# A change to a kernel

A Trainium2 kernel in Tile. Each change is traced through the code before it is run; then its result is given, and at the end why.

## The inputs

From the reference program:

~~~python
D_MODEL = 1024
BATCH = 1
SEQ = 512
DEPTH = 2
GRID_W = 64
CTX_LEN = 256
HEAD_DIM = 64
BRANCH_W = D_MODEL // 2
MIX_W = 2 * BRANCH_W
NA_HEADS = BRANCH_W // HEAD_DIM
NA_WIN_ROWS = 8
NA_WIN_COLS = 16
GQA_HEADS = BRANCH_W // HEAD_DIM
GQA_KV_HEADS = 2
GQA_GROUP = GQA_HEADS // GQA_KV_HEADS
GQA_KV_W = GQA_KV_HEADS * HEAD_DIM
ROPE_THETA = 10000.0
ROPE_FREQS = HEAD_DIM // 4
Q_BLOCK = 128
RWKV_HEADS = BRANCH_W // HEAD_DIM
DECAY_LORA = 32
ICLR_LORA = 32
HY_WIDTH = BRANCH_W
HY_ORDER = 2
HY_POS_BANDS = 16
HY_POS_DIM = 1 + 2 * HY_POS_BANDS
HY_FILTER_HIDDEN = 64
HY_DECAY_TARGET = 1e-2
HY_FAST_DECAY_PCT = 0.3
HY_SLOW_DECAY_PCT = 1.5
NORM_EPS = 1e-6
RWKV_GN_EPS = 64e-5
N_ATTN_LAYERS = (DEPTH + 1) // 2
N_REC_LAYERS = DEPTH // 2
ATTN_SPLITS = (BRANCH_W, BRANCH_W, BRANCH_W, BRANCH_W, BRANCH_W, GQA_KV_W, GQA_KV_W, BRANCH_W)
ATTN_IN = 6 * BRANCH_W + 2 * GQA_KV_W
RWKV_SHIFT_W = 3 * BRANCH_W + 2 * DECAY_LORA + 2 * ICLR_LORA
DEPTH_2 = 1
N_MEM = 256
def setup_inputs(seed=0):
    out = dict(first_inputs(seed))
    for name, value in second_inputs(seed + 1).items():
        if name != "x":
            out[name + "_2"] = value
    return out
def setup_inputs(seed=0):
    import zlib
    import numpy as np
    out = dict(_drawn_inputs(seed))
    spreads = {}
    factors = {'gqa_q_gain': 5.488,
     'gqa_k_gain': 5.287,
     'rwkv_gn_w': 3.266,
     'rwkv_gn_b': 2.762,
     'ffn1_pre_norm_2': 3.41,
     'ffn1_post_norm_2': 4.354,
     'cmp_pos_k_2': 64.0,
     'dn_out_norm_2': 35.923,
     'mem_norm_2': 8.0,
     'mix_post_norm_2': 10.984,
     'ffn2_pre_norm_2': 19.877,
     'ffn2_post_norm_2': 34.564,
     'cmp_pos_v_2': 8.0,
     'cmp_k_w1_2': 7.744,
     'cmp_k_w2_2': 7.523,
     'cmp_v_w1_2': 2.852,
     'rel_bias_2': 6.023}
    for name, (base, spread) in spreads.items():
        noise = np.random.default_rng([zlib.crc32(name.encode()), seed]).standard_normal(out[name].shape)
        drawn = base * np.exp(spread * noise) if base else spread * noise
        out[name] = jnp.asarray(drawn.astype(out[name].dtype))
    for name, factor in factors.items():
        out[name] = (out[name] * factor).astype(out[name].dtype)
    return out
~~~

## The kernel

This version passes the check below. Parts that the changes do not touch are left out, as marked.

~~~python
import itertools
import math
from contextlib import ExitStack, contextmanager
import numpy as np
import concourse.bass as bass
import concourse.tile as tile
from concourse import mybir
F32 = mybir.dt.float32
F32R = mybir.dt.float32r
AF = mybir.ActivationFunctionType
OP = mybir.AluOpType
AX = mybir.AxisListType
PSUM = bass.MemoryType.PSUM
D = 1024
S = 512
CTX = 256
# ... lines 17 to 23 left out
        self.tiles = tiles
# ... lines 25 to 30 left out
        self.tiles = tiles
# ... lines 32 to 38 left out
class Base:
    def __init__(self, tc, es):
        self.tc, self.nc = tc, tc.nc
        nc = self.nc
        P = lambda **kw: es.enter_context(tc.tile_pool(**kw))
        self.const = P(name="const", bufs=1)
        self.small = P(name="small", bufs=4)
        self.ident = self.const.tile([128, 128], F32, name="ident")
        nc.gpsimd.memset(self.ident, 0.0)
        nc.gpsimd.affine_select(self.ident, self.ident, pattern=[[-1, 128]],
                                compare_op=OP.not_equal, fill=1.0, base=0,
                                channel_multiplier=1)
# ... lines 51 to 53 left out
    def weights(self, raw=3, hi=2, lo=2, side="left", size=1024, eng=None):
        P = lambda **kw: self.tc.tile_pool(side=side, **kw)
# ... lines 56 to 64 left out
    def psum(self, cols=512, tag="mm", parts=128):
        pool = getattr(self, tag)
        return pool.tile([parts, cols], F32, name=tag, padded_shape=[128, 512])
# ... lines 68 to 86 left out
    def rstd(self, ss, n, eps, scale=1.0):
# ... lines 88 to 153 left out
class Norm:
# ... lines 155 to 160 left out
    def scale(self, i, x):
# ... lines 162 to 169 left out
def ffn(b, norm, x, w_gate, w_up, w_down, post, done_cb):
    nc, tc = b.nc, b.tc
    FF = 2816
    with ExitStack() as es:
        P = lambda **kw: es.enter_context(tc.tile_pool(**kw))
# ... lines 175 to 239 left out
class Adaln:
# ... lines 241 to 246 left out
        nc.scalar.activation(th, ccols, AF.Tanh, scale=0.5)
# ... lines 248 to 262 left out
        row = pool.tile([128, 512], F32, name="xt", bufs=2)
        nc.vector.tensor_copy(row, p)
        return row
    def modulation(self, pool, place, gcol, A, B, tags, halves=(0, 1)):
        b, nc = self.b, self.b.nc
        for n in [n for h in halves for n in (h, 2 + h)]:
# ... lines 269 to 272 left out
            pv = p.rearrange("p (q j) -> p j q", j=2)
            bv = self.bcol[:, None, 4 * n:4 * n + 4].to_broadcast([128, 2, 4])
            qs = slice(4 * (n % 2), 4 * (n % 2) + 4)
# ... lines 276 to 300 left out
class Softmax:
    def __init__(self, b, work, tags=("mm", "tr"), bufs=3):
        self.b, self.work, self.tags, self.bufs = b, work, tags, bufs
    def probs(self, q, pieces, total, ri=None):
# ... lines 305 to 313 left out
        for j, (k, bias) in enumerate(pieces):
# ... lines 315 to 323 left out
            if bias is None:
# ... lines 325 to 328 left out
                src.append((p, off, m))
            else:
                cut = lambda a: a.rearrange("p (x k) -> p x k", k=bias.shape[2])
                nc.vector.tensor_tensor_reduce(cut(s[:, off:off + m]), cut(p), bias, 1.0, NEG, OP.add, OP.max, mx[:, j:j + 1])
                src.append((s[:, off:off + m], off, m))
# ... lines 334 to 346 left out
    def transpose(self, p, dst, nk):
        b, nc = self.b, self.b.nc
        g = 0
        turn = 0
        while g < nk:
            m = min(3 if nk == 6 else 4, nk - g)
            t = b.psum(m * 128, self.tags[1])
            for j in range(m):
                nc.tensor.transpose(t[:, j * 128:j * 128 + 128], p[:, (g + j) * 128:(g + j) * 128 + 128], b.ident)
            tv = t.rearrange("p (a b) -> p a b", a=m)
            if turn % 2:
                nc.vector.tensor_copy(dst[:, g:g + m], tv)
            else:
                nc.scalar.activation(dst[:, g:g + m], tv, AF.Copy)
            turn += 1
            g += m
# ... lines 363 to 371 left out
def gemm_T(b, w, c0, ncols, hh, hl, segs, evac, first=False, mid=None, pre=None, step=256):
    KT = hh.shape[1]
    todo = []
    for c in range(0, ncols, step):
        n = min(step, ncols - c)
        nj = n // 128
        ps = {}
# ... lines 379 to 388 left out
        def part(kb, wb, s, o, t, ps=ps, nj=nj):
# ... lines 390 to 398 left out
        if mid:
# ... lines 400 to 404 left out
            todo.append((c, nj, ps, half))
            continue
        for kb in range(0, KT // q, 2):
            wb = [block(x, c, n) for x in range(kb, min(kb + 2, KT // q))]
            if first and c == 0:
# ... lines 410 to 421 left out
    for c, nj, ps, half in todo:
# ... lines 423 to 445 left out
        ps = []
# ... lines 447 to 457 left out
def silu2(b, work, dst, p):
# ... lines 459 to 461 left out
    nc.scalar.activation(th, p, AF.Tanh, scale=0.5)
    if dst is None:
        dst = th
    nc.vector.scalar_tensor_tensor(dst, th, 1.0, p, op0=OP.add, op1=OP.mult)
    return dst
def attn_layer(b, I, A, B, gates, modulate, consts, open_x, fill_a, fill_b):
    nc, tc = b.nc, b.tc
    T = S + CTX
# ... lines 470 to 485 left out
    def put(dst, f):
        def evac(j, ps):
            for s, (o, t, _) in enumerate(segs):
                f(dst[:, j, o:o + t], ps[s])
        return evac
    with b.banks(mm=4, tr=2, ac=2), tc.tile_pool(name="attn_h", bufs=1, side="right") as hp, \
# ... lines 492 to 499 left out
        def half(h):
            for k in range(4 * h, 4 * h + 4):
                for s, (o, t, _) in enumerate(segs):
                    x, ts = xT[h][:, k % 4, o:o + t], slice(o, o + t)
                    m, a = A[:, s, k:k + 1], B[:, s, k:k + 1]
                    nc.scalar.activation(hh[:, k, ts], x, AF.Identity, scale=m, bias=a)
                    nc.vector.tensor_scalar(x, x, m, a, op0=OP.mult, op1=OP.add)
                    nc.vector.tensor_sub(hl[:, k, ts], x, hh[:, k, ts].bitcast(F32))
        modulate(work, place, ("tr", "tr"), 0)
        pre = [b.wblock(w_in[0:512, c:c + 256], 4, 256, parts=places[c // 256]) for c in (0, 256)]
        half(0)
        modulate(work, place, ("tr", "tr"), 1)
        def queries(j, ps):
            d = qaT[:, j]
            by = lambda x, how: x.rearrange(f"p ({how}) -> p r b c", b=4, c=16)
            nc.scalar.activation(by(d[:, 0:S], "b c r"), by(ps[0], "r b c"), AF.Copy, scale=0.125)
            nc.scalar.activation(d[:, S:T], ps[1], AF.Copy, scale=0.125)
# ... lines 517 to 531 left out
        for j in range(2):
            for cs in range(2):
                g = gain[:, j + 2 * cs]
                nc.vector.tensor_tensor(rope[:, j, cs], rope[:, j, cs], g[:, None, :].to_broadcast([128, 4, 64]), op=OP.mult)
        gemm_T(b, w_in, 512, 512, hh, hl, segs, put(kaT, lambda d, p: nc.scalar.activation(d, p, AF.Copy)))
        def values(j, ps):
            v = vT[:, j]
            grid = lambda x: x.rearrange("p (r c) -> p r c", c=64)
            by = lambda x: grid(x)[:, :, 8:56].rearrange("p r (g c) -> p g r c", c=8)
            nc.scalar.activation(v[:, 128:512].rearrange("p (g r c) -> p g r c", g=6, r=8), by(ps[0]), AF.Copy)
# ... lines 542 to 544 left out
        def turn_v(j):
            v = vT[:, j]
            for i, n in ((0, 4), (4, 2)):
                p = b.psum(n * 128, "tr")
                for m in range(n):
                    nc.tensor.transpose(p[:, m * 128:m * 128 + 128], v[:, (i + m) * 128:(i + m) * 128 + 128], b.ident)
# ... lines 551 to 557 left out
        def qk(c, i, p):
# ... lines 559 to 571 left out
            nc.vector.tensor_tensor(hv(q), hv(q), r[:, :, None].to_broadcast([128, nh, 64]), op=OP.mult)
# ... lines 573 to 576 left out
            else:
                yo = y[:, 0:2].bitcast(F32)
                ex = lambda a: a[:, :, None, :].to_broadcast([128, nh, 2, 64])
            if i < 4:
                qs = q.rearrange("p (h a s f) -> p h a s f", h=nh, a=2, s=2)
                ts = t.rearrange("p (h a s f) -> p h a s f", h=nh, a=2, s=2)
                sn = rope[:, j, 1, i].rearrange("p (a s f) -> p a s f", a=2, s=2)
                for s in range(2):
                    nc.vector.tensor_tensor(ts[:, :, :, s], qs[:, :, :, 1 - s],
                                            sn[:, None, :, s].to_broadcast([128, nh, 2, 16]), op=OP.mult)
                nc.vector.tensor_tensor(y1, y1, rope[:, j, 0, i][:, None, :].to_broadcast([128, nh, 64]), op=OP.mult)
                nc.vector.tensor_tensor(yo, ex(y1), ex(hv(t)), op=OP.add)
            else:
                nc.vector.tensor_tensor(yo, ex(hv(q)), ex(gain[:, j][:, None, :].to_broadcast([128, nh, 64])), op=OP.mult)
# ... lines 591 to 593 left out
            todo.append((c, i, y))
            if c:
                turn(*todo.pop(0))
        def turn(c, i, y):
            n = 4 if c < 2 else 2
            tp = b.psum(n * 128, "tr")
            for m in range(n):
                nc.tensor.transpose(tp[:, m * 128:m * 128 + 128], y[:, m].bitcast(F32).rearrange("p h d -> p (h d)"), b.ident)
# ... lines 602 to 618 left out
    def open_o():
        op = PL(name="attn_o", bufs=1)
        o_hi.append(op.tile([128, 4, T], F32R, name="oh"))
        o_lo.append(op.tile([128, 4, T], F32R, name="ol"))
    open_o()
    def attend(sm, pr, qT, kT, v, g2, okt):
        for qg in range(3):
            lat = qg < 2
            nk = 6 if lat else 2
            kt0 = 0 if lat else 4
            pT = sm.work.tile([128, 2, nk, 256], F32, name="pT", padded_shape=[128, 2, 6, 256])
            ri = sm.work.tile([128, 2, 2], F32, name="ri2")
            for p in range(2):
                keys = lambda a, e: [k[:, a:e] for k in kT(p)]
                for i in range(2):
                    t = qg * 2 + i
                    q = qT(p)[:, t * 128:t * 128 + 128]
                    pp = sm.probs(q, [(keys(0 if lat else 512, 768), None)], nk * 128, ri[:, i, p:p + 1])
# ... lines 637 to 643 left out
    def gated(sm, o, ri, g2, hi, lo):
        rp = b.psum(256, sm.tags[1])
        rb = sm.work.tile([128, 4, 64], F32, name="ot")
        nc.gpsimd.tensor_scalar(rb, ri.rearrange("q i p -> q (i p)")[:, :, None].to_broadcast([128, 4, 64]), 1.0, 0.0,
                                op0=OP.mult, op1=OP.add)
        for i in range(2):
            nc.tensor.transpose(rp[:, i * 128:i * 128 + 128],
                                rb[:, 2 * i:2 * i + 2].rearrange("q p d -> q (p d)"), b.ident)
# ... lines 652 to 656 left out
    def attend_na(sm, pr, E):
# ... lines 658 to 696 left out
        for qg in range(3):
            lat = qg < 2
            nk = 4 if lat else 2
            pT = sm.work.tile([128, 2, 4, 256], F32, name="pT")
            ri = sm.work.tile([128, 2, 2], F32, name="ri2")
            for x in range(2):
                i = 2 * qg + x
                ps, m = scores(i)
                at = [0, m - 384] if lat else []
                at += [m - 256, m - 128]
                for p in range(2):
                    s = probs(ps[p], m, i, 2 * pr + p, ri[:, x, p:p + 1])
                    t = b.psum(512, "tr")
                    for j, a in enumerate(at):
                        nc.tensor.transpose(t[:, j * 128:j * 128 + 128], s[:, a:a + 128], b.ident)
# ... lines 712 to 714 left out
                    if lat:
                        nc.vector.tensor_copy(pT[:, p, 2:4, xs], tv[:, 2:4])
            o = b.psum(256, "ac")
            for x in range(2):
                i, xs = 2 * qg + x, slice(128 * x, 128 * x + 128)
                tiles = [(4, slice(0, 128)), (5, slice(0, 128))]
                if lat:
# ... lines 722 to 729 left out
            if lat:
# ... lines 731 to 734 left out
    with b.banks(mm=4, tr=2, ac=1, fx=1), tc.tile_pool(name="na_e", bufs=1, side="right") as ep, \
# ... lines 736 to 738 left out
        for pr in range(4):
# ... lines 740 to 744 left out
    with b.banks(mm2=2, tr=2, ac=1, fx=1), ExitStack() as es, tc.tile_pool(name="gq_w", bufs=2, side="right") as work:
        sm = Softmax(b, work, ("mm2", "tr"), 5)
        for pr in range(4):
# ... lines 748 to 756 left out
    def evac(c, i, p):
        cs = slice(c * 256, c * 256 + 256)
        lat = i < 4
        src = I["x"] if lat else I["ctx"]
        r = (i if lat else i - 4) * 128
        xr, t = next(xrs), next(ts)
        nc.gpsimd.dma_start(xr, src[r:r + 128, cs])
        nc.vector.tensor_mul(t, p, gates[:, 0 if lat else 1, cs])
        nc.vector.tensor_add(x1[:, i, cs], t, xr)
        if lat and "x1_dram" in I:
# ... lines 767 to 770 left out
def head_scale(b, work, sq, nt, n, eps, tags=("ac", "tr")):
    nc = b.nc
    p = b.psum(nt * 8, tags[0])
    for pr in range(4):
# ... lines 775 to 788 left out
    for g in range(0, nt, 4):
        m = min(4, nt - g)
        t = b.psum(m * 128, tags[1])
        for i in range(m):
            nc.tensor.transpose(t[0:8, i * 128:i * 128 + 128], ss[:, (g + i) * 8:(g + i) * 8 + 8], b.ident)
        nc.scalar.activation(rows[:, g * 128:(g + m) * 128], t[0:8], AF.Copy)
    return rows
class RecIn:
    def __init__(self, b, I, hold, dram, lath, latl, ctxh, ctxl):
        self.b, self.I, self.vec = b, I, I["rec_cols"]
        self.lath, self.latl = lath, latl
        self.hh, self.hl = Cat([lath, ctxh]), Cat([latl, ctxl])
        T = S + CTX
# ... lines 802 to 820 left out
    def shift(self, work, dst, p, mc, segs):
        nc, vec = self.b.nc, self.vec
        for o, t, _ in segs:
# ... lines 824 to 828 left out
            nc.vector.scalar_tensor_tensor(dst(o, t), s, vec["muh"][:, mc:mc + 1], u, op0=OP.mult, op1=OP.add)
    def recurrent(self, xp, x1, sq, A, B):
        b, nc, tc, vec, r = self.b, self.b.nc, self.b.tc, self.vec, self.r
        T = S + CTX
# ... lines 833 to 835 left out
        with tc.tile_pool(name="rec_h", bufs=1, side="right") as hp, \
                tc.tile_pool(name="rec_w", bufs=2, side="right") as work:
            kT = hp.tile([128, 4, T], F32, name="kT")
# ... lines 839 to 841 left out
            def ev_k(j, ps):
                self.shift(work, lambda o, t: kT[:, j, o:o + t], self.padded(ps, segs), 4 + j, segs)
                nc.sync.dma_start(r["k"][j], kT[:, j])
# ... lines 845 to 847 left out
            gemm_T(b, w, 512, 512, hh, hl, segs, ev_k, first=True)
            def sq_k(pr):
                t = work.tile([128, T], F32, name="vs")
                nc.scalar.activation(t, kT[:, pr], AF.Square, scale=vec["k_k"][:, pr:pr + 1])
# ... lines 852 to 854 left out
            for pr in range(4):
                kk = work.tile([128, T], F32, name="vs")
                for o, t in ((0, 512), (512, 256)):
                    p = b.psum(t, "mm")
                    nc.tensor.matmul(p, b.exp8[:, pr * 128:pr * 128 + 128], rows[:, o:o + t], start=True, stop=True)
                    nc.vector.scalar_tensor_tensor(kk[:, o:o + t], kT[:, pr, o:o + t],
                                                   vec["k_k"][:, pr:pr + 1], p, op0=OP.mult, op1=OP.mult)
                nc.sync.dma_start(r["kk"][pr], kk)
    def values(self):
        b, nc, tc, r = self.b, self.b.nc, self.b.tc, self.r
        T = S + CTX
# ... lines 866 to 880 left out
    def rest(self, at):
        b, nc, tc, vec, r = self.b, self.b.nc, self.b.tc, self.vec, self.r
        w = self.I["rec_w_in"]
        lat = [(0, 512, "mm")]
        with tc.tile_pool(name="rr_w", bufs=2, side="right") as work, b.weights(side="right", size=512):
# ... lines 886 to 892 left out
            def ev_h(j, ps):
                p = self.padded(ps, lat)
# ... lines 895 to 900 left out
            for c0, n, ev in ((2176, 1536, ev_h), (3712, 512, ev_g("ghy")), (1664, 512, ev_g("grw"))):
                for c in range(0, n, 256):
                    with at(turn / 10):
                        gemm_T(b, w, c0 + c, 256, self.lath, self.latl, lat, lambda j, ps: ev(c // 128 + j, ps))
                    turn += 1
CW = math.exp(-0.5) / 2
def rwkv(b, I, r, dram, late, rest, conv):
# ... lines 908 to 914 left out
    with ExitStack() as es:
        P = lambda **kw: es.enter_context(tc.tile_pool(side="left", **kw))
        cp = P(name="rw_c", bufs=1)
        w3 = P(name="rw_3", bufs=4)
        bp = P(name="rw_b", bufs=2)
        scratch = ExitStack()
        wp = scratch.enter_context(tc.tile_pool(name="rw_w", bufs=1, side="left"))
# ... lines 922 to 938 left out
        mask, rsc = I["k_rwmask"], I["k_rwsc"]
# ... lines 940 to 943 left out
        def decays(o, d, h):
            lat, pr0 = o["w"] > 1, 2 * h
            a = wins[d][o["w"]]
            ws, prs = slice(a, a + H), slice(pr0, pr0 + 2)
            n = 3 if lat else 2
# ... lines 949 to 951 left out
            G = wp.tile([128, 2, H], F32, name="G", bufs=2)
            ta = wp.tile([128, 2, H], F32, name="ta")
            kd = wp.tile([128, 2, H], F32, name="kd", bufs=2)
            z = b.mm2.tile([128, 2, 512], F32, name="mm2")
            for j, o_ in enumerate((64 + 32 * d, 32 * d)):
                for q in range(2):
                    nc.tensor.matmul(z[:, j, q * H:q * H + H], wu[o_:o_ + 32, (pr0 + q) * 128:(pr0 + q) * 128 + 128],
                                     r["lora"][o_:o_ + 32, ws], start=True, stop=True, tile_position=(o_, 0))
            for j in range(2):
                for q in range(2):
                    pr = pr0 + q
                    dst = ta[:, q] if j == 0 else G[:, q, ::-1] if d else G[:, q]
                    nc.scalar.activation(dst, z[:, j, q * H:q * H + H], AF.Tanh, scale=0.5,
                                         bias=half[:, 1 - j, d * 4 + pr:d * 4 + pr + 1])
                    if j == 0:
                        nc.gpsimd.tensor_scalar(kd[:, q], ta[:, q], ka[:, 0, pr:pr + 1], ka[:, 1, pr:pr + 1],
                                                op0=OP.mult, op1=OP.add)
            nc.gpsimd.tensor_scalar(G, G, 1.0, 1.0, op0=OP.mult, op1=OP.add)
            Gf = G.rearrange("p a t -> p (a t)")
            nc.vector.tensor_tensor_scan(Gf, rm.rearrange("p a b -> p (a b)"), Gf, 0.0, op0=OP.mult, op1=OP.add)
            EP = wp.tile([128, 4, 65], F32, name="EP")
            nc.gpsimd.memset(EP[:, :, 0:1], 1.0)
            nc.scalar.activation(EP[:, :, 1:65], Gf.rearrange("p (a t) -> p a t", a=4), AF.Exp, scale=-CW)
            nc.scalar.activation(Gf, Gf, AF.Exp, scale=CW)
            nc.gpsimd.tensor_scalar(o["PC"][h][:, d].rearrange("p a c -> p (a c)"), EP[:, :, 64], 1.0, 0.0,
                                    op0=OP.mult, op1=OP.add)
            EPv = EP.rearrange("p (a c) t -> p a c t", a=2)
            nc.gpsimd.tensor_mul(kd, x["k"], kd)
            if lat:
                nc.sync.dma_start(kbd[d, prs, :, ws].rearrange("r p t -> p r t"), kd)
            nc.vector.scalar_tensor_tensor(ta, ta, 1.0, x["kk"], op0=OP.add, op1=OP.mult)
            KR = w3.tile([128, 2, 2, 2, 64], F32, name=f"KR{d}")
            for q, (nm, sh) in enumerate((("kk", 0), ("r", 1)) if lat else (("kk", 0),)):
                (nc.gpsimd if q else nc.vector).tensor_mul(KR[:, :, :, q], chunks(x[nm], d), EPv[:, :, :, sh:sh + 64])
            o["KR"][h].append(KR)
            kT = wp.tile([128, 2, 2, 2, 64], F32, name=f"kT{d}")
# ... lines 988 to 1028 stand in the diff
        def prep(o, h):
            o["PC"].append(w3.tile([128, 2, 2, 2], F32, name="PC"))
# ... lines 1031 to 1039 stand in the diff
                for d in range(2):
                    a = wins[d][o["w"]]
                    nc.sync.dma_start(o["v"][h][d], r["v"][2 * h:2 * h + 2, :, a:a + 128].rearrange("r p t -> p r t"))
        def values(o, h):
            out = []
            for d in range(2):
                v = o["v"][h][d]
                kr = slice(64 * d, 64 * d + 64)
                if d:
                    nc.gpsimd.tensor_scalar(vpad[:, :, 64:192], v[:, :, ::-1], 1.0, 0.0, op0=OP.mult, op1=OP.add)
                VU = bp.tile([128, 2, 256], F32, name=f"VU{d}")
                p = b.psum(512, "iv")
                for c in range(2):
                    for pr in range(2):
                        m = slice(256 * c + 128 * pr, 256 * c + 128 * pr + 128)
                        if d:
                            nc.tensor.transpose(p[:, m], vpad[:, pr, 64 * c:64 * c + 128], b.ident)
                        else:
                            nc.tensor.transpose(p[0:64, m], v[:, pr, 64 * c:64 * c + 64], b.ident)
                nc.scalar.activation(VU[kr].rearrange("p c f -> p (c f)"), p[kr], AF.Copy)
                out.append(VU)
            return out
        def steps(o, c, VU):
            for g in range(2):
                ST[g] = rwkv_step(b, bp, o, VU[g], g, c, ST[g], diag[g], Y, 2 * o["w"] + c)
        def invert(o):
            o["T"] = unit_inverse(b, wp, bp, o["N"], (64, 0), "iv")
        def prep_of(i, h):
            if i < 6:
                if h == 0:
                    ws.append(window(i))
# ... lines 1071 to 1096 left out
        with at(0.8):
            rwkv_bonus(b, I, r, kbd, bonus, "tr")
        rest(at)
        ro = P(name="ro", bufs=2)
        with at(0.95):
            rwkv_out(b, I, r, ro, bonus, Y, slice(1, 3), ("iv", "tr"))
        z = conv(at)
        with at(0.95):
            rwkv_out(b, I, r, ro, bonus, Y, slice(0, 4, 3), ("iv", "tr"))
    return Y, z
def unit_inverse(b, wp, bp, N, u0, tag="tr"):
    nc = b.nc
    L = wp.tile([128, 32, 32], F32, name="inv_n")
    nc.vector.transpose(L, N[:, None, :, 0:32].to_broadcast([128, 2, 16, 32]).rearrange("p e m t -> p t e m"))
    X = wp.tile([128, 32, 16], F32, name="inv_x")
    nc.gpsimd.memset(X, 0.0)
    nc.gpsimd.tensor_scalar(bass.AP(tensor=X.tensor, offset=X.offset, ap=[X.ap[0], [33, 16], [16, 2]]),
                            b.odd[:, None, :].to_broadcast([128, 16, 2]), 1.0, 0.0, op0=OP.mult, op1=OP.add)
    for s in range(31):
        w = s // 2 + 1
        tmp = wp.tile([128, 136], F32, name="inv_t")
        tmp = tmp[:, :(31 - s) * w].rearrange("p (a b) -> p a b", b=w)
        sh = [128, 31 - s, w]
        nc.vector.tensor_tensor(tmp, L[:, s + 1:, s:s + 1].to_broadcast(sh), X[:, s:s + 1, 0:w].to_broadcast(sh),
                                op=OP.mult)
        nc.vector.tensor_add(X[:, s + 1:, 0:w], X[:, s + 1:, 0:w], tmp)
    T = bp.tile([128, 16, 64], F32, name="TT")
    Tn = wp.tile([128, 16, 32], F32, name="inv_n", padded_shape=[128, 32, 32])
    nc.vector.transpose(Tn.rearrange("p m (j e) -> p j e m", e=2), X.rearrange("p t j -> p j t"))
    nc.vector.transpose(T.rearrange("p m (e t) -> p e m t", e=2), Tn[:, None].to_broadcast([128, 2, 16, 32]))
    for u in u0:
        nc.gpsimd.memset(T[u + 32:u + 64, :, 0:32], 0.0)
    mm = nc.tensor.matmul
    P1 = wp.tile([128, 16, 32], F32, name="inv_x")
    for first in (True, False):
        p = b.psum(512, tag)
        for k in range(16):
            ps = slice(k * 32, k * 32 + 32)
            for u in u0:
                r0, r1 = slice(u, u + 32), slice(u + 32, u + 64)
                if first:
                    mm(p[r1, ps], N[r0, k, 32:64], Tn[r0, k], start=True, stop=True, tile_position=(u, u + 32))
                else:
                    mm(p[r0, ps], P1[r1, k], T[r1, k, 32:64], start=True, stop=True, tile_position=(u + 32, u))
# ... lines 1141 to 1151 stand in the diff
    b.nc.tensor.matmul(out[rr, cols], T[rr, k], R[rr, cols], start=True, stop=True, tile_position=(u, u))
def rwkv_step(b, bp, o, VU, h, c, ST, diag, Y, n):
    nc = b.nc
    DG = diag[n % 2]
    heads = [(hd, d) for hd in range(4) for d in range(2)]
    kr = [slice(0, 64), slice(64, 128)]
    ur = kr[::-1]
    R = U = Q = Pb = b.psum(256, "ru")
    Rs = bp.tile([128, 256], F32, name="Rs")
    mm = nc.tensor.matmul
    T, KR, kn = o["T"], o["KR"][h], o["kn"][h]
    hc = lambda hd: slice(hd * 64, hd * 64 + 64)
    for hd, d in heads:
        mm(R[ur[d], hc(hd)], o["AK"][h][kr[d], 4 * c + hd], VU[d][kr[d], c, hc(hd)],
           start=hd == 0, stop=ST is None and hd == 3, skip_group_check=True)
    if ST is not None:
        for pr in range(2):
            for d in range(2):
                mm(R[ur[d], pr * 128:pr * 128 + 128], KR[d][:, pr, c, 0], DG[:, d, pr],
                   start=False, stop=pr == 1, skip_group_check=True)
    nc.vector.tensor_copy(Rs, R)
    for hd, d in heads:
        solve_T(b, U, T, Rs, 64 - 64 * d, 8 * h + 4 * c + hd, hc(hd))
    cp = (lambda o_, i_: nc.vector.tensor_copy(o_, i_)), (lambda o_, i_: nc.scalar.activation(o_, i_, AF.Copy))
# ... lines 1176 to 1178 left out
    if n < 11:
        new = bp.tile([128, 2, 2, 64], F32, name="ST", bufs=3)
        for pr in range(2):
            for d in range(2):
                for q in range(2):
                    mm(Q[64 * q:64 * q + 64, (d * 2 + pr) * 64:(d * 2 + pr) * 64 + 64],
                       kn[d][:, c, pr, 64 * q:64 * q + 64], VU[d][:, c, hc(2 * pr + q)],
# ... lines 1186 to 1192 left out
        nc.vector.tensor_tensor(new, src, o["PC"][h][:, :, :, c:c + 1].to_broadcast([128, 2, 2, 64]), op=OP.mult)
# ... lines 1194 to 1196 left out
    if n > 3:
        for first in (True, False):
            for pr in range(2):
                for d in range(2):
                    for q in range(2):
                        out = Pb[64 * q:64 * q + 64, (d * 2 + pr) * 64:(d * 2 + pr) * 64 + 64]
                        if first:
                            mm(out, DG[:, d, pr, 64 * q:64 * q + 64], KR[d][:, pr, c, 1],
                               start=pr == 0 and d == 0, stop=False, skip_group_check=True)
                        else:
                            mm(out, VU[d][:, c, hc(2 * pr + q)], o["DD"][h][:, d, 4 * c + 2 * pr + q],
# ... lines 1208 to 1222 left out
        for pr in range(4):
# ... lines 1224 to 1236 left out
def rwkv_out(b, I, r, work, bonus, Y, part, tags):
    nc, vec = b.nc, I["rec_cols"]
    n = 2
    N = n * 128
    cut = lambda x: x.rearrange("p (a t) -> p a t", t=128)[:, part]
    for pr in range(4):
        y = cut(Y[:, pr])
        p = b.psum(N, tags[0]).rearrange("p (a t) -> p a t", t=128)
        nc.tensor.matmul(p, b.blk64, y, start=True, stop=True)
        nc.vector.scalar_tensor_tensor(y, p, -1.0 / 64, y, op0=OP.mult, op1=OP.add)
    def sq(pr):
        t = work.tile([128, N], F32, name="t")
# ... lines 1249 to 1251 left out
    for pr in range(4):
# ... lines 1253 to 1256 left out
        p = b.psum(N, tags[pr % 2]).rearrange("p (a t) -> p a t", t=128)
# ... lines 1258 to 1265 left out
def sine(b, work, dst, p, bias, n):
# ... lines 1267 to 1275 left out
    nc.scalar.activation(dst, x, AF.Sin)
# ... lines 1277 to 1286 left out
def hy_spectra(b, I, kn, sd, tag, es):
    nc, tc = b.nc, b.tc
    mm = nc.tensor.matmul
    ep = es.enter_context(tc.tile_pool(name="hs_e", bufs=1, side="left"))
# ... lines 1291 to 1310 left out
    for o in range(2):
        for g in range(2):
            w3 = ep.tile([65, 2, 256], F32, name="w3")
            c0 = o * 512 + g * 256
            nc.sync.dma_start(w3[0:64], I["hy_w3"].rearrange("k (d c) -> k d c", d=2)[:, :, c0:c0 + 256])
            nc.sync.dma_start(w3[64:65], I["hy_b3"].rearrange("k (d c) -> k d c", d=2)[:, :, c0:c0 + 256])
            we = ep.tile([65, 2, 256], F32, name="we")
            nc.vector.tensor_add(we[:, 0], w3[:, 0], w3[:, 1])
            nc.vector.tensor_sub(we[:, 1], w3[:, 0], w3[:, 1])
# ... lines 1320 to 1322 left out
            for m in range(4):
# ... lines 1324 to 1329 left out
                nc.vector.tensor_tensor(t, p.rearrange("p (d c) -> p d c", d=2),
                                        win[:, None, :].to_broadcast([128, 2, 256]), op=OP.mult)
# ... lines 1332 to 1334 left out
                for x in range(2):
                    nc.scalar.activation(s[:, x], t[:, x], AF.Square, scale=I["k_eow"][:, 2 * (m > 0) + x:2 * (m > 0) + x + 1])
# ... lines 1337 to 1343 left out
            nc.vector.tensor_copy(kn[o][g], nrm)
            nc.gpsimd.tensor_tensor(kn[o][g], kn[o][g], b.mhalf[:, :2], op=OP.pow)
            for x in range(2):
                K = ep.tile([128, 2, 2, 256], F32, name="K")
                for f in range(2):
# ... lines 1349 to 1357 left out
                    nc.scalar.activation(t, a, AF.Copy, scale=2.0 / 1024)
# ... lines 1359 to 1361 left out
def hy_conv(b, I, r, kn, sd, zp, tag, at):
    nc, tc = b.nc, b.tc
    vec = I["rec_cols"]
    with ExitStack() as es:
        P = lambda **kw: es.enter_context(tc.tile_pool(side="right", **kw))
# ... lines 1367 to 1378 left out
        def forward(o, g):
            zT = work.tile([128, 4, 256], F32, name="zT", bufs=1)
            for par in range(2):
                p = b.psum(512, tag)
                for i in range(2):
                    for j in range(2):
                        m = slice(256 * i + 128 * j, 256 * i + 128 * j + 128)
                        nc.tensor.transpose(p[:, m], z[2 * g + j][:, 256 * i + par:256 * i + 256:2], b.ident)
                nc.scalar.activation(zT[:, 2 * par:2 * par + 2], p.rearrange("p (i c) -> p i c", i=2), AF.Copy)
            G = work.tile([128, 4, 512], F32, name="G")
# ... lines 1389 to 1417 left out
        def inverse(o, g, G):
            for j in range(2):
                zj = z[2 * g + j]
                p = b.psum(512, tag)
                for par in range(2):
                    for x in range(2):
                        for f in range(2):
                            ms = slice(f * 256 + j * 128, f * 256 + j * 128 + 128)
                            nc.tensor.matmul(p[:, par * 256:par * 256 + 256], G[:, 2 * x + par, ms], inv[2 * x + par][:, f],
# ... lines 1427 to 1430 left out
                nc.scalar.activation(zj, zj, AF.Copy, scale=vec["skip"][:, o, jj:jj + 1])
                zv = zj.rearrange("p (t e) -> p t e", e=2)
                nc.vector.scalar_tensor_tensor(zv, p.rearrange("p (e t) -> p t e", e=2), kn[o][g][:, j:j + 1], zv,
# ... lines 1434 to 1449 left out
def rec_out(b, I, hh, hl, x1, gate, fin, x, norm):
    nc, tc = b.nc, b.tc
    with tc.tile_pool(name="rec_x", bufs=3, side="right") as work:
# ... lines 1453 to 1465 left out
        def done(i):
# ... lines 1467 to 1470 left out
            norm.scale(i, x[:, i])
        w = I["rec_w_out"]
        blk = lambda c, kb, parts=None: b.wblock(w[kb * 512:kb * 512 + 512, c * 256:c * 256 + 256], 4, 256, parts)
# ... lines 1474 to 1479 left out
        for c in range(2):
            parts = [[work.tile([128, 1024], F32R, name=f"ew{kb}{x}", bufs=1) for x in "hl"] if c else None for kb in range(2)]
            wb = [blk(c, kb, parts[kb]) for kb in (1, 0)][::-1]
# ... lines 1483 to 1488 left out
            early.append((pb, wb[0]))
# ... lines 1490 to 1495 left out
def mem_kv(b, I, kmT, vm, tag):
    nc, tc = b.nc, b.tc
    with tc.tile_pool(name="mem_h", bufs=1, side="left") as hp, tc.tile_pool(name="mem_w", bufs=2, side="left") as work:
# ... lines 1499 to 1501 left out
        for i in range(2):
            x = work.tile([128, D], F32, name="xn", bufs=2)
            nc.gpsimd.dma_start(x, I["mem"][i * 128:i * 128 + 128, :])
            xs.append(x)
# ... lines 1506 to 1512 left out
def mix_dn_in(b, I, uh, ul, hold, dnp):
    nc, tc = b.nc, b.tc
    w = I["w_in_2"]
    lat = [(0, 512, "mm")]
    r = {"sm": hold.tile([128, S], F32, name="sm"),
         "dn": [dnp.tile([128, S], F32, name=f"dn{i}") for i in range(12)]}
    with tc.tile_pool(name="mi_w", bufs=2, side="left") as work:
        def small():
# ... lines 1521 to 1527 left out
            nc.scalar.activation(sm, p, AF.Tanh, scale=0.5)
# ... lines 1529 to 1549 left out
            nc.vector.tensor_tensor(y[a4].rearrange("p (c t) -> p c t", c=8), gv[:, :, 63:64].to_broadcast([4, 8, 64]), gv,
# ... lines 1551 to 1555 left out
        def ev_dn(j, ps):
# ... lines 1557 to 1564 left out
            nc.scalar.activation(th, y, AF.Tanh, scale=0.5)
            nc.vector.scalar_tensor_tensor(r["dn"][j], th, 1.0, y, op0=OP.add, op1=OP.mult)
        gemm_T(b, w, 1304, 512, uh, ul, lat, ev_dn, first=True)
        small()
        gemm_T(b, w, 1816, 1024, uh, ul, lat, lambda j, ps: ev_dn(4 + j, ps))
    return r
def mix_gates(b, I, uh, ul, d, work, tag):
    nc = b.nc
    def ev(j, ps):
        t = work.tile([128, S], F32, name="gt")
        nc.scalar.activation(t, ps[0], AF.Tanh, scale=0.5)
        nc.sync.dma_start(d[j], t)
    gemm_T(b, I["w_branch_gate"], 0, 3 * D, uh, ul, [(0, 512, tag)], ev, step=128)
def mix_in(b, I, uh, ul, hold, zp, r, tag):
    nc, tc = b.nc, b.tc
    w = I["w_in_2"]
    lat = [(0, 512, tag)]
# ... lines 1582 to 1587 left out
    with tc.tile_pool(name="mi_w", bufs=2, side="left") as work:
        def ev_z(c, i, p):
            th = work.tile([128, 256], F32, name="zt")
            nc.scalar.activation(th, p, AF.Tanh, scale=0.5)
# ... lines 1592 to 1610 left out
        def ev_q(j, ps):
            x = work.tile([128, 2, S], F32R, name="kl")
            nc.scalar.activation(x[:, 0], ps[0], AF.Copy, scale=-0.125)
# ... lines 1614 to 1617 left out
        gemm_T(b, w, 512, 256, uh, ul, lat, ev_kv, step=128)
        gemm_T(b, w, 768, 128, uh, ul, lat, lambda j, ps: ev_kv(2, ps))
        gemm_T(b, w, 1024, 128, uh, ul, lat, lambda j, ps: ev_kv(3, ps))
        gemm_T(b, w, 0, 512, uh, ul, lat, ev_q, step=128)
# ... lines 1622 to 1631 left out
        gemm_T(b, w, 3360, 512, uh, ul, lat,
               lambda j, ps: nc.scalar.activation(r["qm"][:, j], ps[0], AF.Copy, scale=128.0 ** -0.5), step=128)
def compress(b, I, r, hold):
# ... lines 1635 to 1638 left out
    with tc.tile_pool(name="cmp", bufs=1, side="left") as pool, tc.tile_pool(name="cmp_w", bufs=4, side="left") as wp:
        for kv in range(2):
# ... lines 1641 to 1645 left out
            for g in range(2):
                nc.vector.tensor_tensor(Bp[:, :, g], blocks(src[:, g]), pos[:, :, None].to_broadcast([128, 16, 31]), op=OP.add)
# ... lines 1648 to 1660 left out
            for m in range(2):
                th = pool.tile([128, 62], F32, name="hth")
                nc.scalar.activation(th, ps[m], AF.Tanh, scale=0.5)
# ... lines 1664 to 1680 left out
def rel_strip(b, I, pool, dram):
# ... lines 1682 to 1689 left out
    row = pool.tile([8, 640], F32, name="row")
    for c in range(2):
        p = b.psum(320, "tr", 8)
# ... lines 1693 to 1699 left out
def nsa(b, I, r, kc, vc, E, gn, od, work):
# ... lines 1701 to 1706 left out
    for i in range(4):
# ... lines 1708 to 1710 left out
        for pr in range(4):
# ... lines 1712 to 1714 left out
            for br in range(3):
                for p in range(2):
# ... lines 1717 to 1732 left out
                    nc.scalar.activation(s, s, AF.Exp, scale=-1.0, bias=nm, accum_out=sm)
                    nc.vector.reciprocal(ri, sm)
                    nc.gpsimd.tensor_scalar(s, s, gn[:, i, br * 8 + h:br * 8 + h + 1], ri, op0=OP.mult, op1=OP.mult)
                    t = b.psum(512, "tr")
                    if br == 0:
                        nc.tensor.transpose(t[0:nb, 0:128], s, b.ident)
                        nc.vector.tensor_copy(pC[0:nb, p], t[0:nb, 0:128])
                        continue
                    for j in range(i + 1):
                        nc.tensor.transpose(t[:, j * 128:j * 128 + 128], s[:, j * 128:j * 128 + 128], b.ident)
                    dst, tv = pT[br - 1][:, 0:i + 1, p], t[:, 0:n].rearrange("p (a b) -> p a b", b=128)
                    if br == 1:
                        nc.scalar.activation(dst, tv, AF.Copy)
                    else:
                        nc.vector.tensor_copy(dst, tv)
# ... lines 1748 to 1773 left out
def sm_natural(b, r, hold):
    nc = b.nc
    g = hold.tile([128, 4, 128], F32, name="smn")
    p = b.psum(512, "tr")
    for i in range(4):
        nc.tensor.transpose(p[:, i * 128:i * 128 + 128], r["sm"][:, i * 128:i * 128 + 128], b.ident)
    nc.vector.tensor_copy(g, p.rearrange("p (i c) -> p i c", i=4))
    return g
def deltanet(b, I, r, smn, on, cp, bp, dn_in):
    nc, tc = b.nc, b.tc
    mm = nc.tensor.matmul
    T = {n: cp.tile([128, 4, S], F32, name="T" + n) for n in ("kbe", "qe")}
# ... lines 1786 to 1794 left out
    with tc.tile_pool(name="dn_p", bufs=1, side="left") as pp:
        DS = pp.tile([128, 4, 4, 64], F32, name="DS")
        DI = pp.tile([128, 4, 4, 64], F32, name="DI")
        for hd in range(4):
            p = b.psum(512, "mm")
            mm(p, b.sel4[32:36, hd * 128:hd * 128 + 128], r["sm"][32:36], start=True, stop=True,
               tile_position=(32, 0))
            nc.scalar.activation(gl[:, hd], p[:, 63::64], AF.Exp)
            pv = p.rearrange("p (i h t) -> p i h t", i=4, h=2)
            for h in range(2):
                hr = slice(64 * h, 64 * h + 64)
                nc.vector.tensor_tensor(DI[hr, :, hd], pv[hr, :, h],
                                        smn[hr, :, 32 + hd:33 + hd].to_broadcast([64, 4, 64]), op=OP.subtract)
        nc.vector.tensor_scalar(DI, DI, 0.0, None, op0=OP.min)
        nc.scalar.activation(DI, DI, AF.Exp)
        for i in range(4):
            nc.gpsimd.tensor_mul(DS[:, i], DI[:, i], I["k_dnmask"][:, 0][:, None, :].to_broadcast([128, 4, 64]))
            nc.vector.tensor_mul(DI[:, i], DI[:, i], I["k_dnmask"][:, 1][:, None, :].to_broadcast([128, 4, 64]))
        for i in range(4):
            ts = slice(i * 128, i * 128 + 128)
            x, tl = {}, {}
            for n, o_ in (("q", 0), ("k", 4), ("v", 8)):
                p = b.psum(512, "tr")
                for hd in range(4):
                    nc.tensor.transpose(p[:, hd * 128:hd * 128 + 128], r["dn"][o_ + hd][:, ts], b.ident)
# ... lines 1820 to 1832 left out
                bc = lambda a: a[:, :, None].to_broadcast([128, 4, 128])
# ... lines 1834 to 1849 left out
                for nm, src in outs:
# ... lines 1851 to 1853 left out
                    if nm in T:
                        dst = T[nm][:, :, ts]
                    else:
                        dst = tl[nm] = pp.tile([128, 4, 128], F32, name="t" + nm)
# ... lines 1858 to 1865 left out
            pv = p[:, 0:256].rearrange("p (h t) -> p h t", h=4)
            for u in (0, 32, 64, 96):
                c0, rw = u % 64, slice(u, u + 32)
# ... lines 1869 to 1935 left out
def merge(b, I, br, od, gd, acc, work, tag, out=None):
# ... lines 1937 to 1944 left out
    def ev(j, ps):
        th = work.tile([128, S], F32, name="th", bufs=3)
        nc.gpsimd.dma_start(th, gd[j])
        dst = acc[:, j] if br == 1 else th
        nc.vector.scalar_tensor_tensor(dst, th, 1.0, ps[0], op0=OP.add, op1=OP.mult)
# ... lines 1950 to 1976 left out
def mixer(b, I, norm, hs, dram):
# ... lines 1978 to 1981 left out
    P = lambda es, name, bufs, side: es.enter_context(tc.tile_pool(name=name, bufs=bufs, side=side))
# ... lines 1983 to 1991 left out
    on = bp.tile([128, 4, 512], F32, name="on", bufs=1)
# ... lines 1993 to 2030 left out
def main(tc, I, out):
    nc = tc.nc
    with ExitStack() as es:
        b = Base(tc, es)
        dram = es.enter_context(tc.tile_pool(name="dram", bufs=1, space=bass.MemoryType.DRAM))
        I = dict(I)
# ... lines 2037 to 2046 left out
        first = ExitStack()
        fp = first.enter_context(tc.tile_pool(name="p_first", bufs=1, side="left"))
# ... lines 2049 to 2055 left out
        def open_x():
            yc = hy.enter_context(tc.tile_pool(name="ctx_h", bufs=1, side="right"))
            hp = hx.enter_context(tc.tile_pool(name="lat_h", bufs=1, side="right"))
            lat_hl.extend(hp.tile([128, 8, S], F32R, name=n) for n in ("lath", "latl"))
            hp = hc.enter_context(tc.tile_pool(name="ctx_l", bufs=1, side="right"))
            lat_hl.append(yc.tile([128, 8, CTX], F32R, name="ctxh"))
            lat_hl.append(hp.tile([128, 8, CTX], F32R, name="ctxl"))
# ... lines 2063 to 2068 left out
        kn = [[fp.tile([128, 2], F32, name=f"kn{o}{g}") for g in range(2)] for o in range(2)]
# ... lines 2070 to 2112 left out
        with b.banks(mm2=1, ru=2, tr=1, iv=1, mm=2):
# ... lines 2114 to 2154 left out
        ms = ExitStack()
# ... lines 2156 to 2230 left out
def layout(a):
# ... lines 2232 to 2239 left out
    for q0, k0, n in ((16, 8, 32), (0, 0, 24), (48, 40, 24)):
        t = np.full((8, 16, 15, n), NEG, rpb.dtype)
        for q in range(q0, q0 + 16):
            first = min(max(q - 8, 0), 48)
# ... lines 2244 to 2293 left out
    I = {n: nc.dram_tensor("in_" + n, v.shape, mybir.dt.from_np(v.dtype), kind="ExternalInput").ap()
         for n, v in arrays.items()}
# ... lines 2296 to 2300 left out
~~~

## The check

Each version is built for the chip and then run in the instruction-level simulator with its race detector on. The run must end, and the outputs must be finite and agree with the reference within bounds. A version can fail by a data race, a semaphore race, a deadlock, NaN or inf, wrong values, a read of memory that it has not written, or a refusal by the build. The simulator fills memory that was never written with NaN and refuses most reads of bytes that still belong to an earlier tile. Tile gives a tile its slot at its first write; tiles of one tag take their slots in the order in which the code first writes them, while other ready work may be reordered; a deadlock over slots is found when the kernel is built.

## Change 1, to the kernel above

~~~diff
--- before.py
+++ after.py
@@ -988,41 +988,51 @@
             for q, src in ((1 - d, ta), (d, kd)):
                 nc.vector.tensor_mul(kT[:, :, :, q], chunks(src, d), chunks(G, 0))
             return kT
-        def products(o, d, h, kT):
+        def products(o, h, kT):
             lat = o["w"] > 1
-            kr, u0 = slice(64 * d, 64 * d + 64), 64 - 64 * d
-            n = 128 if lat else 64
-            KR, AK = o["KR"][h][d], o["AK"][h]
+            AK, KR = o["AK"][h], o["KR"][h]
+            ms = slice(8 * h, 8 * h + 8)
             ps = b.mm2.tile([128, 2, 512], F32, name="mm2")
             for c in range(2):
                 for pr in range(2):
-                    for q in range(2):
-                        qs = slice(64 * q, 64 * q + 64)
+                    for x in range(2):
+                        for d in range(2):
+                            for q in range(2):
+                                qs = slice(64 * q, 64 * q + 64)
+                                y = d ^ x
+                                m = 4 * c + 2 * pr + q
+                                nc.tensor.matmul(ps[64 * y:64 * y + 64, x, m * 64:m * 64 + 64], kT[d][qs, pr, c, y],
+                                                 KR[d][qs, pr, c, 0], start=True, stop=True,
+                                                 tile_position=(64 * q, 64 * y))
+            pv = ps[:, 1].rearrange("p (m t) -> p m t", t=64)
+            for d in range(2):
+                u0 = 64 - 64 * d
+                nc.scalar.activation(o["N"][u0:u0 + 32, ms], pv[u0:u0 + 32], AF.Copy, scale=-0.5)
+                nc.scalar.activation(o["N"][u0 + 32:u0 + 64, ms, 0:32], pv[u0 + 32:u0 + 64, :, 32:64], AF.Copy, scale=-0.5)
+            nc.vector.tensor_tensor(AK, ps[:, 0].rearrange("p (m t) -> p m t", t=64),
+                                    mask[:, 0][:, None, :].to_broadcast([128, 8, 64]), op=OP.mult)
+            if lat:
+                ps = b.mm2.tile([128, 2, 512], F32, name="mm2")
+                for d in range(2):
+                    for c in range(2):
+                        for pr in range(2):
+                            for q in range(2):
+                                qs = slice(64 * q, 64 * q + 64)
+                                m = 4 * c + 2 * pr + q
+                                nc.tensor.matmul(ps[:, d, m * 64:m * 64 + 64], kT[d][qs, pr, c].rearrange("p x t -> p (x t)"),
+                                                 KR[d][qs, pr, c, 1], start=True, stop=True)
+                for d in range(2):
+                    nc.vector.tensor_tensor(o["DD"][h][:, d], ps[:, d].rearrange("p (m t) -> p m t", t=64),
+                                            mask[:, 1 + d][:, None, :].to_broadcast([128, 8, 64]), op=OP.mult)
+            for d in range(2):
+                kn = w3.tile([128, 2, 2, 128], F32, name=f"kn{d}")
+                p = b.psum(512, "tr")
+                for c in range(2):
+                    for pr in range(2):
                         m = 2 * c + pr
-                        nc.tensor.matmul(ps[:, q, m * n:m * n + n], kT[qs, pr, c].rearrange("p x t -> p (x t)"),
-                                         KR[qs, pr, c, 0:n // 64].rearrange("p x t -> p (x t)"),
-                                         start=True, stop=True)
-            pv = ps[:, :, 0:4 * n].rearrange("p q (m x t) -> p q m x t", m=4, t=64)
-            by = lambda v: v.rearrange("p (m q) t -> p q m t", q=2)
-            bc = lambda mk, k: mk[:, None, None, :].to_broadcast([k, 2, 4, 64])
-            ms = slice(8 * h, 8 * h + 8)
-            for blk in range(2):
-                rw = slice(u0 + 32 * blk, u0 + 32 * blk + 32)
-                if blk:
-                    nc.scalar.activation(by(o["N"][rw, ms, 0:32]), pv[rw, :, :, 0, 32:64], AF.Copy, scale=-0.5)
-                else:
-                    nc.scalar.activation(by(o["N"][rw, ms]), pv[rw, :, :, 0], AF.Copy, scale=-0.5)
-            nc.vector.tensor_tensor(by(AK[kr]), pv[kr, :, :, 0], bc(mask[kr, 0], 64), op=OP.mult)
-            if lat:
-                nc.vector.tensor_tensor(by(o["DD"][h][:, d]), pv[:, :, :, 1], bc(mask[:, 1 + d], 128), op=OP.mult)
-            kn = w3.tile([128, 2, 2, 128], F32, name=f"kn{d}")
-            p = b.psum(512, "tr")
-            for c in range(2):
-                for pr in range(2):
-                    m = 2 * c + pr
-                    nc.tensor.transpose(p[:, m * 128:m * 128 + 128], kT[:, pr, c].rearrange("p x t -> p (x t)"), b.ident)
-            nc.scalar.activation(kn.rearrange("p c r f -> p (c r f)"), p, AF.Copy, scale=rsc[:, d:d + 1])
-            o["kn"][h].append(kn)
+                        nc.tensor.transpose(p[:, m * 128:m * 128 + 128], kT[d][:, pr, c].rearrange("p x t -> p (x t)"), b.ident)
+                nc.scalar.activation(kn.rearrange("p c r f -> p (c r f)"), p, AF.Copy, scale=rsc[:, d:d + 1])
+                o["kn"][h].append(kn)
         def window(w):
             return {"w": w, "KR": [[], []], "kn": [[], []], "PC": [], "AK": [], "DD": [],
                     "N": bp.tile([128, 16, 64], F32, name="N")}
@@ -1031,9 +1041,7 @@
             o["AK"].append(w3.tile([128, 8, 64], F32, name="AK"))
             if o["w"] > 1:
                 o["DD"].append(w3.tile([128, 2, 8, 64], F32, name="DD"))
-            kT = [decays(o, d, h) for d in range(2)]
-            for d in range(2):
-                products(o, d, h, kT[d])
+            products(o, h, [decays(o, d, h) for d in range(2)])
         def load_values(o):
             o["v"] = [[bp.tile([128, 2, 128], F32, name="vw", bufs=4) for d in range(2)] for h in range(2)]
             for h in range(2):
@@ -1141,11 +1149,7 @@
         pv = p.rearrange("p (m t) -> p m t", m=16)
         for j, u in enumerate(u0):
             rw = slice(u + 32, u + 64) if first else slice(u, u + 32)
-            dst = P1[rw] if first else T[rw, :, 32:64]
-            if j:
-                nc.vector.tensor_copy(dst, pv[rw])
-            else:
-                nc.scalar.activation(dst, pv[rw], AF.Copy)
+            nc.scalar.activation(P1[rw] if first else T[rw, :, 32:64], pv[rw], AF.Copy)
     return T
 def solve_T(b, out, T, R, u, k, cols):
     rr = slice(u, u + 64)
~~~

### Trace

1. The diff, hunk by hunk.
- Hunk 1 rewrites `products` to take both `kT[d]` at once. The product with `KR[d][..., 0]` becomes 32 matmuls of 64×64 into one `mm2` tile `[128, 2, 512]`, bank index `x`, with `tile_position=(64 * q, 64 * y)`. `N` and `AK` are evacuated from it. The `DD` product moves to a second `mm2` tile, bank index `d`. The `kn` transposes move into a loop over `d` (tags `tr`, `kn0`, `kn1`).
- Hunk 2 calls `products(o, h, [...])` once instead of twice.
- Hunk 3 sends both evacuations in `unit_inverse` to ScalarE; the VectorE copy for `j == 1` goes.

2. Shapes of the first tile. `ps` is 2 × 512 fp32 per partition, so `ps[:, 0]` is one 2 KiB bank and `ps[:, 1]` the next. `kT[d]` is `[128, pr, c, x, 64]`, so `kT[d][qs, pr, c, y]` is 64 partitions × 64 columns; `KR[d][qs, pr, c, 0]` is 64 × 64. The output is 64 partitions × 64 columns. The row position `64 * q` equals the start of `qs`; the column position `64 * y` equals the output's first partition. The operands are SBUF in, PSUM out, all fp32: legal.

3. Values of the first tile. Old code: the stationary operand was `kT[qs, pr, c]` flattened as `(x t)`, so output partitions 64y..64y+63 came from `kT[..., y]`. `AK[kr]` read half `y = d`; `N` read from `u0 = 64 - 64 * d`, half `y = 1 - d`. New code: `y = d ^ x`, so `x = 0` gives `y = d` (bank 0, read by `AK`) and `x = 1` gives `y = 1 - d` (bank 1, read by `N`). The old head index was `(m q)` with `m = 2 * c + pr`, which is `4c + 2pr + q`, the new `m`. Columns `m * 64` run from 0 (m = 0) to 448..511 (m = 7). For each `x`, `d = 0, 1` cover both partition halves, so both banks are fully written. The mathematics agrees.

4. Written-bits. Every matmul has `start=True, stop=True`. The Trainium skill, "PSUM — Partial Sum Buffer", states that a first matmul clears bits and not data over its bank and quadrants, then overwrites its own elements. Nothing accumulates here, so earlier results in the bank survive.

5. Bank use by row tile in the first tile. Old line: `ps[:, q, m * n:m * n + n]`. The bank index was `q`, the same index that picks the row tile through `qs`, so row tile 0 wrote only bank 0 and row tile 64 only bank 1. New line: `ps[64 * y:64 * y + 64, x, m * 64:m * 64 + 64]`, with `q` the innermost loop. By hand:
- c=0, pr=0, x=0, d=0, q=0: y=0, m=0, tile (0, 0), bank 0, partitions 0–63, columns 0–63.
- next, q=1: y=0, m=1, tile (64, 0), bank 0, partitions 0–63, columns 64–127.
- d=1, q=0 and 1: y=1, tiles (0, 64) and (64, 64), bank 0, partitions 64–127, m=0 and 1.
- middle, c=1, pr=0, x=1, d=0: y=1, m=4 and 5, tiles (0, 64) and (64, 64), bank 1, partitions 64–127.
- last, c=1, pr=1, x=1, d=1: y=0, m=6 and 7, tiles (0, 0) and (64, 0), bank 1, partitions 0–63.

Each consecutive pair q=0, q=1 uses different row tiles and the same bank and the same two quadrants.

6. Is that pair ordered? The two matmuls write disjoint columns and read disjoint partitions of `kT` and `KR`, so no data dependency joins them. The Trainium skill, "TensorE: Matmul & The Clock Gate", states that matmuls in distinct row groups run concurrently, starting a few nanoseconds apart; they start and end in program order, but they overlap. The Trainium skill, "PSUM — Partial Sum Buffer", states that different row tiles may not access the same bank at once, that software must synchronise them, and that such a pair on one bank and quadrant raised the collision error at four or more fp32 columns; these write 64. Tile serialises same-bank pairs of two different engines, while two TensorE instructions get queue order only. No line of the new loop adds a wait between q=0 and q=1. This is a PSUM bank conflict, present in all 16 pairs of the loop, first met in the first `prep` call, at the second matmul.

7. The second tile (`lat` only). `ps[:, d, m * 64:m * 64 + 64]` takes stationary `kT[d][qs, pr, c]` as 64 × 128 and moving `KR[d][qs, pr, c, 1]`, written by `decays` when `lat` holds (`("r", 1)`). With d=0, c=0, pr=0: q=0 writes bank 0, columns 0–63 from row tile 0; q=1 writes bank 0, columns 64–127 from row tile 64, all 128 partitions. The same conflict recurs from window 2 on. The values match the old `pv[:, :, :, 1]` times `mask[:, 1 + d]`.

8. Evacuation of `N` and `AK`. For d=0, u0=64: `N[64:96, ms]` takes all 64 columns, `N[96:128, ms, 0:32]` takes columns 32–63; d=1 does the same at 0 and 32. These are the bytes the old `blk` loop wrote, so the reads in `unit_inverse` see the same coverage. ScalarE reads bank 1 and VectorE bank 0, both after the matmuls by tile dependency. The `AK` product has one PSUM input and one SBUF input, `mask[:, 0]`, over 128 partitions; the old code read `mask[kr, 0]` for both `d`, together the same 128 partitions. Closed.

9. Slots. `mm2=1` suggests one slot; the pool's construction is left out. Order of first writes: `z` (d=0), `z` (d=1), first `ps`, second `ps`. Each tile's readers need only earlier tiles, so each slot is released before the next is written. `kT0` and `kT1` have separate tags in `wp` and were already both live before `products`. The count of `mm2` tiles per call falls to one or stays at two. `tr` tiles are written and copied one after the other, and `o["kn"][h]` is still appended in order d=0, d=1. No cycle arises.

10. Hunk 3. With `u0 = (64, 0)` and `first`, ScalarE copies partitions 96–127 then 32–63 into `P1`; otherwise 64–95 then 0–31 into `T[rw, :, 32:64]`. The two copies write disjoint partitions and neither reads the other's output. PSUM to SBUF in fp32 by `AF.Copy` is legal on ScalarE, and the waits of the removed VectorE copy are regenerated by Tile for the new instruction.

11. Weighing. Values, coverage, slots and engine legality hold. The one fault is the loss of the bank-per-row-tile layout: steps 5 and 6 show two row tiles writing bank 0, partitions 0–63, with nothing but queue order between them, on every schedule that issues them in code order, and step 7 repeats it. The run is expected to stop on a PSUM bank conflict in the first `products` call.

Verdict before the run: it fails with a data race (chance of passing: 10 in 100).

### Result

The version failed with a data race.

~~~text
PsumBankConflict: PSUM bank conflict (core 0): PE WRITE(mm2_7462) and the earlier PE WRITE(mm2_7462) both use PSUM bank 0, partitions 0-31, and nothing orders them: the earlier instruction is PE instruction #3824 and engine PE is only synchronized with PE instructions through #3811. PSUM collision: two Tensor Engine matmuls from different row tiles (stationary operands at SBUF partitions 0 and 64, tiling mode 64x64) write the same PSUM bank quadrant (partitions 0-63 and 0-63) without ordering. The PE array runs different row tiles of one tiling mode concurrently; on trn2 this is NRT error 1004 (PSUM_COLLISION) at 4 or more fp32 columns per matmul and silently wrong sums at 1-2 columns.
Prior Instruction I-7463 :  PE Matmult wait:S[Activation_49]>=560 out=[dt.float32@mm2_7462_set:[[1024, 64], [1, 64]]] in=[dt.float32@KR0_7427_set:[[512, 64], [1, 64]], dt.float32@kT0_7429_set:[[512, 64], [1, 64]]] start_tensor_calc=True stop_tensor_calc=True tile_size=(64, 64) tile_position=(0, 0) 
Current Instruction I-7464 :  PE Matmult out=[dt.float32@mm2_7462_set+64:[[1024, 64], [1, 64]]] in=[dt.float32@KR0_7427_set+32768:[[512, 64], [1, 64]], dt.float32@kT0_7429_set+32768:[[512, 64], [1, 64]]] start_tensor_calc=True stop_tensor_calc=True tile_size=(64, 64) tile_position=(64, 0) 
~~~

## Trying a fix

Steps 5 and 6 found this. I-7463, tile_position (0, 0), and I-7464, (64, 0), with output offset +64, are the m=0 and m=1 matmuls of their hand trace. Step 7 gives the same fault in the `DD` tile. Both tiles need bank index `q`, with evacuation views to match.

~~~diff
--- before.py
+++ after.py
@@ -1001,15 +1001,16 @@
                                 qs = slice(64 * q, 64 * q + 64)
                                 y = d ^ x
-                                m = 4 * c + 2 * pr + q
-                                nc.tensor.matmul(ps[64 * y:64 * y + 64, x, m * 64:m * 64 + 64], kT[d][qs, pr, c, y],
+                                m = 256 * x + 64 * (2 * c + pr)
+                                nc.tensor.matmul(ps[64 * y:64 * y + 64, q, m:m + 64], kT[d][qs, pr, c, y],
                                                  KR[d][qs, pr, c, 0], start=True, stop=True,
                                                  tile_position=(64 * q, 64 * y))
-            pv = ps[:, 1].rearrange("p (m t) -> p m t", t=64)
+            pv = ps.rearrange("p q (x m t) -> p q x m t", x=2, t=64)
+            by = lambda v: v.rearrange("p (m q) t -> p q m t", q=2)
+            bc = lambda k: mask[:, k][:, None, None, :].to_broadcast([128, 2, 4, 64])
             for d in range(2):
                 u0 = 64 - 64 * d
-                nc.scalar.activation(o["N"][u0:u0 + 32, ms], pv[u0:u0 + 32], AF.Copy, scale=-0.5)
-                nc.scalar.activation(o["N"][u0 + 32:u0 + 64, ms, 0:32], pv[u0 + 32:u0 + 64, :, 32:64], AF.Copy, scale=-0.5)
-            nc.vector.tensor_tensor(AK, ps[:, 0].rearrange("p (m t) -> p m t", t=64),
-                                    mask[:, 0][:, None, :].to_broadcast([128, 8, 64]), op=OP.mult)
+                nc.scalar.activation(by(o["N"][u0:u0 + 32, ms]), pv[u0:u0 + 32, :, 1], AF.Copy, scale=-0.5)
+                nc.scalar.activation(by(o["N"][u0 + 32:u0 + 64, ms, 0:32]), pv[u0 + 32:u0 + 64, :, 1, :, 32:64], AF.Copy, scale=-0.5)
+            nc.vector.tensor_tensor(by(AK), pv[:, :, 0], bc(0), op=OP.mult)
             if lat:
                 ps = b.mm2.tile([128, 2, 512], F32, name="mm2")
@@ -1019,10 +1020,10 @@
                             for q in range(2):
                                 qs = slice(64 * q, 64 * q + 64)
-                                m = 4 * c + 2 * pr + q
-                                nc.tensor.matmul(ps[:, d, m * 64:m * 64 + 64], kT[d][qs, pr, c].rearrange("p x t -> p (x t)"),
+                                m = 256 * d + 64 * (2 * c + pr)
+                                nc.tensor.matmul(ps[:, q, m:m + 64], kT[d][qs, pr, c].rearrange("p x t -> p (x t)"),
                                                  KR[d][qs, pr, c, 1], start=True, stop=True)
+                pv = ps.rearrange("p q (e m t) -> p q e m t", e=2, t=64)
                 for d in range(2):
-                    nc.vector.tensor_tensor(o["DD"][h][:, d], ps[:, d].rearrange("p (m t) -> p m t", t=64),
-                                            mask[:, 1 + d][:, None, :].to_broadcast([128, 8, 64]), op=OP.mult)
+                    nc.vector.tensor_tensor(by(o["DD"][h][:, d]), pv[:, :, d], bc(1 + d), op=OP.mult)
             for d in range(2):
                 kn = w3.tile([128, 2, 2, 128], F32, name=f"kn{d}")
~~~

Row tile 0 now writes only bank 0 and row tile 64 only bank 1, in both tiles. Each bank holds 2 × 4 × 64 = 512 columns, so no space is added. The views restore head order 4c + 2pr + q. ScalarE and VectorE now read the same two banks, but Tile orders such pairs, as it did in the version before the change. A fault hidden in the new 64×64 matmuls or in the ScalarE copies of `unit_inverse` is the remaining risk, and looks small. Chance of passing: 88 in 100.

The patched version passed the check.

The run confirms that no two row tiles share a bank unordered in either tile, and that values and slots hold; the patched version was not run on a chip. The patch cures the fault. It gives up the split in which VectorE read bank 0 and ScalarE bank 1 of the first tile: both engines now read both banks, in an order that Tile sets. The `unit_inverse` hunk passed with the rest but was not tested alone.

## Why change 1 failed

The deciding rule is the one that step 6 quotes: different row tiles may not write one bank and quadrant at once, and software has to keep them apart. Before the change `ps[:, q, m * n:m * n + n]` did so, with one bank per row tile. A chip would be harmed: the message reports error 1004 at four or more fp32 columns, and these matmuls write 64.

The trace in hindsight. The forecast before the first run was right, and steps 5 and 6 decided it. Step 9's count, "falls to one or stays at two", holds only for the `mm2` tiles of `products` counted per `prep`; a single `products` call went from one to one or two, and with the two `z` tiles the total per `prep` goes from four to three or four. Step 9 also rested on the left-out pool construction; the patched version was built and ran, so there is no slot deadlock in it. Step 7's second conflict lay behind the point where the failing run stopped, so no run showed it; in the patched version that tile is indexed by `q` as well.

To carry over. When a change re-indexes the PSUM output of matmuls whose operands start at different partitions, check that matmuls from different row tiles of one tiling mode do not land in the same bank and quadrant unless a wait or an explicit drain orders them; queue order on TensorE alone does not separate them.
